# A change to a kernel

A Trainium2 kernel in raw Bass for eight cores. Each change is traced through the code before it is run; then its result is given, and at the end why.

## The inputs

From the reference program:

~~~python
D_MODEL = 1024
BATCH = 8
SEQ = 8192
DEPTH = 1
N_META = 16
BLOCK = 128
PAD = BLOCK - N_META
HG_HEADS = 4
HG_K = 128
HG_V = 128
HG_KW = HG_HEADS * HG_K
HG_VW = HG_HEADS * HG_V
SUB = 16
ATT_HEADS = 8
ATT_KV_HEADS = 2
HEAD_DIM = 64
ATT_QW = ATT_HEADS * HEAD_DIM
ATT_KVW = ATT_KV_HEADS * HEAD_DIM
WINDOW = 128
ROPE_THETA = 10000.0
N_BRANCH = 2
D_FF = ((-(-8 * D_MODEL // 3) + 255) // 256) * 256
EPS = 1e-5
ALPHA = (2.0 * DEPTH) ** 0.25
BETA = (8.0 * DEPTH) ** -0.25
SPLIT_SIZES = (HG_KW, HG_KW, HG_VW, HG_VW, ATT_QW, ATT_KVW, ATT_KVW, N_BRANCH * D_MODEL)
IN_W = sum(SPLIT_SIZES)
kernel_name = "hgrn2_swa_sink_hybrid_deepnorm"
def setup_inputs(seed: int = 0) -> dict:
    key = jax.random.key(seed)
    ks = jax.random.split(key, 18)
    f32 = jnp.float32
    nrm = lambda k, shape, s: jax.random.normal(k, shape, f32) * s
    return {
        "x": nrm(ks[0], (BATCH, SEQ, D_MODEL), 1.0),
        "meta_tokens": nrm(ks[1], (N_META, D_MODEL), 1.0),
        "ln_emb_g": 1.0 + nrm(ks[2], (D_MODEL,), 0.02),
        "ln_emb_b": nrm(ks[3], (D_MODEL,), 0.02),
        "w_in": nrm(ks[4], (DEPTH, D_MODEL, IN_W), D_MODEL ** -0.5),
        "hg_lower_bounds": nrm(ks[5], (DEPTH + 1, HG_KW), 0.1),
        "hg_norm_g": 1.0 + nrm(ks[6], (DEPTH, HG_V), 0.02),
        "attn_sinks": nrm(ks[7], (DEPTH, ATT_HEADS), 0.5),
        "w_branch_hg": nrm(ks[8], (DEPTH, HG_VW, D_MODEL), HG_VW ** -0.5),
        "w_branch_attn": nrm(ks[9], (DEPTH, ATT_QW, D_MODEL), ATT_QW ** -0.5),
        "w_out": nrm(ks[10], (DEPTH, D_MODEL, D_MODEL), BETA * D_MODEL ** -0.5),
        "ln1_g": 1.0 + nrm(ks[11], (DEPTH, D_MODEL), 0.02),
        "ln1_b": nrm(ks[12], (DEPTH, D_MODEL), 0.02),
        "w_ffn_in": nrm(ks[13], (DEPTH, D_MODEL, 2 * D_FF), D_MODEL ** -0.5),
        "w_ffn_out": nrm(ks[14], (DEPTH, D_FF, D_MODEL), BETA * D_FF ** -0.5),
        "ln2_g": 1.0 + nrm(ks[15], (DEPTH, D_MODEL), 0.02),
        "ln2_b": nrm(ks[16], (DEPTH, D_MODEL), 0.02),
    }
~~~

## The kernel

This version passes the check below. Parts that the changes do not touch are left out, as marked.

~~~python
import math
import numpy as np
import concourse.bass as bass
import concourse.mybir as mybir
from concourse.bass_utils import run_bass_kernel_spmd
F32 = mybir.dt.float32
BF16 = mybir.dt.bfloat16
U32 = mybir.dt.uint32
AF = mybir.ActivationFunctionType
ALU = mybir.AluOpType
D = 1024
SEQ = 8192
NTILES = SEQ // 128 + 1
N_META = 16
# ... lines 15 to 22 left out
NT = SEQ // 128
NG = NT // 4
# ... lines 25 to 35 left out
class Sems:
    def __init__(self, nc):
        s = nc.alloc_semaphore
        self.tr, self.mp, self.qf, self.s1 = s("pe_tr"), s("pe_meta"), s("pe_qf"), s("pe_s1")
        self.fa, self.v, self.hg = s("pe_fa"), s("pe_v"), s("pe_hg")
        self.fx, self.fy, self.pv = s("pe_fx"), s("pe_fy"), s("pe_pv")
        self.fo, self.fst = s("pe_fo"), s("pe_fst")
        self.gk, self.br, self.s5 = s("pe_gate"), s("pe_branch"), s("pe_wout")
# ... lines 44 to 56 left out
        self.ss, self.og, self.ao = s("dve_ss"), s("dve_og"), s("dve_ao")
# ... lines 58 to 69 left out
        self.hT = [s("d_hT%d" % i) for i in range(4)]
# ... lines 71 to 73 left out
        self.ogT, self.wq, self.rt = s("d_ogT"), s("d_wq"), s("d_rt")
        self.wg = [s("d_wg%d" % i) for i in range(2)]
        self.wb = [s("d_wb%d" % i) for i in range(2)]
        self.wst, self.rs = s("d_wst"), [s("d_rs%d" % i) for i in range(2)]
# ... lines 78 to 85 stand in the diff
        self.h1s = [s("d_h1s%d" % i) for i in range(3)]
        self.hA = [s("d_hA%d" % i) for i in range(4)]
# ... lines 88 to 106 left out
def build():
# ... lines 108 to 113 left out
    meta = din("meta", [N_META, D])
# ... lines 115 to 134 left out
    amask = din("amask", [128, 128], U32)
# ... lines 136 to 139 left out
    wgb_d = dint("wgb_bf", [8, 128, 3072], BF16)
# ... lines 141 to 166 left out
    qd = sb.many("qd", [128, 4, 4, 128], BF16, 2)
    kd = sb.many("kd", [128, 4, 4, 128], BF16, 2)
    am = sb("am", [128, 128], U32)
# ... lines 170 to 192 left out
    wq = sb("wq", [128, 2048], BF16)
    hT = sb.many("hT", [128, 8, 512], BF16, 3)
    ogT = sb.many("ogT", [128, 4, 512], BF16, 2)
    aoT = sb.many("aoT", [128, 4, 512], BF16, 2)
    wg = sb.many("wg", [128, 2048], BF16, 2)
    wb = sb.many("wb", [128, 1024], BF16, 2)
# ... lines 199 to 204 left out
    flat = lambda t: t[:].rearrange("p a b -> p (a b)")
    x0 = [xA[0][:], xA[1][:], flat(ogT[1]).bitcast(F32), flat(aoT[1]).bitcast(F32)]
# ... lines 207 to 212 stand in the diff
    h1b = sb.many("h1b", [128, D], BF16, 8)
    hA = sb.many("hA", [128, 8, 512], BF16, 2)
# ... lines 215 to 225 left out
    ps = nc.alloc_psum_tensor("ps", [128, 8, 512], F32)
    bank = lambda p, k: ps[:, 2 * p + k, :]
    pair = lambda p: ps[:, 2 * p:2 * p + 2, :].rearrange("p a b -> p (a b)")
    S = Sems(nc)
# ... lines 230 to 239 left out
    n_ln1 = lambda p: N_LN1 + p + 1
# ... lines 241 to 243 left out
    wide = [flat(hT[k]).bitcast(F32) for k in (1, 2)]
    mixb = [xB[:], flat(ogT[0]).bitcast(F32), flat(aoT[0]).bitcast(F32), wide[0][:, 0:D], wide[0][:, D:2 * D],
# ... lines 246 to 251 left out
    def tensor(e):
        def mm8(o, left, right):
            for c in range(8):
                i = e.matmul(o, left(c), right(c), start=(c == 0), stop=(c == 7))
            return i
# ... lines 257 to 270 left out
        def meta_kv():
            wait_cast(C_AKV, C_AKV + 1)
            e.wait_ge(S.tm0, 16)
            mm8(ps[M0:M1, 7, 0:256], lambda c: hTm[:, c, :], lambda c: wakv[:, c, :]).then_inc(S.mp, 1)
        def meta_f(h):
# ... lines 276 to 279 left out
            mm8(ps[:, 6, 16 * h:16 * h + 16], lambda c: w[:, c * 256 + 128:c * 256 + 256], lambda c: hTm[:, c, :]).then_inc(S.mp, 1)
        def meta_state():
            wait_cast(C_V, C_V + 1)
            e.wait_ge(S.mD, 3)
            mm8(ps[M0:M1, 7, :], lambda c: hTm[:, c, :], lambda c: wv[:, c, :]).then_inc(S.mp, 1)
# ... lines 285 to 290 left out
        def qf(g, h):
# ... lines 292 to 294 left out
            else:
                e.wait_ge(S.wq, 16 * (4 * (g - 1) + h + 1))
            if h == 0:
                if g < 2:
                    e.wait_ge(S.htc, 4 * g + 4)
                else:
                    for s in range(4):
                        e.wait_ge(S.hT[s], 16 * (g - 1))
# ... lines 303 to 305 left out
            i.then_inc(S.qf, 1)
        def s1(t):
# ... lines 308 to 312 left out
            mm8(bank(p_s1(t), 1)[:, 0:256], hTs, lambda c: wakv[:, c, :]).then_inc(S.s1, 1)
        def vhg(t):
# ... lines 315 to 318 left out
            mm8(bank(P_VHG[s], 0), hTs, lambda c: wv[:, c, :]).then_inc(S.v, 1)
            mm8(bank(P_VHG[s], 1), hTs, lambda c: whg[:, c, :]).then_inc(S.hg, 1)
# ... lines 321 to 328 left out
        def fo(t):
# ... lines 330 to 341 left out
            i.then_inc(S.fo, 1)
        def fst(t):
# ... lines 344 to 347 left out
            i.then_inc(S.fst, 1)
        def scores(t, which, sem):
# ... lines 350 to 364 left out
            i.then_inc(sem, 1)
        def fx(t):
            e.wait_ge(S.qkT[t % 2], 16 * ((t + 1) // 2))
            if t > 1:
                e.wait_ge(S.ao, t - 1)
# ... lines 370 to 377 left out
        def pv(t):
# ... lines 379 to 382 left out
            if t == 1:
                e.wait_ge(S.sl, 32)
# ... lines 385 to 396 left out
        def gate(g, c, p):
            e.wait_ge(S.wg[c % 2], 16 * ((8 * g + c) // 2 + 1))
            w = wg[c % 2]
            for k in range(2):
                mm8(bank(p, k), lambda q: w[:, q * 256 + k * 128:q * 256 + (k + 1) * 128],
                    lambda q: hT[g % 3][:, q, :]).then_inc(S.gk, 1)
        def branch(g, c, p):
            e.wait_ge(S.wb[c % 2], 16 * ((8 * g + c) // 2 + 1))
            if c == 0:
                e.wait_ge(S.ogT, 16 * (4 * g + 4))
                e.wait_ge(S.ao, 4 * g + 4)
            for k, of in ((0, ogT), (1, aoT)):
                for h in range(4):
                    a = k * 512 + h * 128
                    i = e.matmul(bank(p, k), wb[c % 2][:, a:a + 128], of[g % 2][:, h, :], start=(h == 0), stop=(h == 3))
            i.then_inc(S.br, 1)
# ... lines 413 to 486 left out
        for G in range(1, NG):
# ... lines 488 to 558 left out
            gate(g, 6, P_G[6])
            gate_read(g, 5)
            if nxt:
                qf(G + 1, 2)
            pv(t)
            gate_read(g, 6)
            branch(g, 5, P_B[5])
            if nxt:
                qf_read(G + 1, 2)
            branch(g, 6, P_B[6])
            branch_read(g, 5)
            gate(g, 7, P_G[7])
# ... lines 571 to 574 left out
            branch(g, 7, P_B[7])
# ... lines 576 to 584 left out
            fo(t)
            fst(t)
# ... lines 587 to 589 left out
            if nxt:
                qf(G + 1, 3)
# ... lines 592 to 595 left out
                qf_read(G + 1, 3)
                s1(t + 4)
# ... lines 598 to 636 stand in the diff
        s5(t + 1, 1)
        gate_read(g, 7)
# ... lines 639 to 649 left out
        for E in range(NE):
            for s in range(4):
                e.wait_ge(S.hA[s], 32 * (E + 1))
            for j in range(NJ):
# ... lines 654 to 661 left out
                elif E > 0:
# ... lines 663 to 695 left out
    def scalar(e):
        act = e.activation
        v3 = lambda a: a.rearrange("p (c t) -> p c t", c=8)
        def cast_h(t):
# ... lines 700 to 702 left out
            elif t > 10:
                g, s = gs(t - 2)
                e.wait_ge(S.hT[s], 16 * (g - 1))
# ... lines 706 to 712 left out
        def copy_hT(t):
            g, s = gs(t)
            e.wait_ge(S.tr, t)
            e.copy(out=hT[g][:, :, s * 128:(s + 1) * 128], in_=v3(pair(2))).then_inc(S.htc, 1)
        def ex(t):
            a = 256 if t == 1 else 0
            e.wait_ge(S.fx, t)
            if t == 2:
                e.wait_ge(S.sl, 32)
# ... lines 722 to 731 left out
        def vb_thg(t):
            s = gs(t)[1]
            e.wait_ge(S.v, t)
            if t > 2:
                e.wait_ge(S.fst, t - 2)
            elif t == 2:
                e.wait_ge(S.mp, 7)
            e.copy(out=vb[t % 2][:], in_=bank(P_VHG[s], 0)).then_inc(S.vb, 1)
# ... lines 740 to 742 left out
            act(out=thg[:], in_=bank(P_VHG[s], 1), func=AF.Tanh, scale=0.5).then_inc(S.thg, 1)
        def squares(t):
            e.wait_ge(S.fo, t)
            if t > 1:
                e.wait_ge(S.ogT, 16 * (t - 1))
            for h in range(4):
                sl = slice(h * 128, (h + 1) * 128)
                i = act(out=og[:, sl], in_=ps[:, 7, sl], func=AF.Square, accum_out=ss[t % 2][:, h:h + 1])
            i.then_inc(S.sq, 1)
        def state(t):
            if t <= NT:
                e.wait_ge(S.tm, t)
                if t > 2:
                    e.wait_ge(S.fo, t - 2)
                e.copy(out=Rbf[t % 2][:], in_=Tst[:]).then_inc(S.rbf, 1)
        def gate(g, c, p):
            if 8 * g + c > 1:
                e.wait_ge(S.m12, 8 * g + c - 1)
            else:
                e.wait_ge(S.htc, 8)
            for k in range(2):
                e.wait_ge(S.gk, 2 * (8 * g + c) + k + 1)
                act(out=half(thG[c % 2], k), in_=bank(p, k), func=AF.Tanh, scale=0.5).then_inc(S.gt, 1)
        def mix(t, p):
# ... lines 767 to 772 left out
            if t == NT - 6:
                e.wait_ge(S.br, 8 * (NG - 1))
                e.wait_ge(S.gk, 16 * (NG - 1))
            if t == NT:
                e.wait_ge(S.mt, 8 * NG)
# ... lines 778 to 782 left out
        def tanh_qf(g, h):
            n = 4 * g + h
            e.wait_ge(S.qf, n + 1)
# ... lines 786 to 799 left out
        def denominators(t):
            e.wait_ge(S.pv, t)
            if t > 1:
                e.wait_ge(S.ao, t - 1)
# ... lines 804 to 832 left out
        for k in (0, 2):
# ... lines 834 to 853 left out
            if k == 0:
                e.wait_ge(S.snk, 32)
                for p in (64, 96):
                    act(out=snk[p:p + 1, :], in_=snk[p:p + 1, :], func=AF.Exp).then_inc(S.aset, 1)
# ... lines 858 to 861 left out
                for i in range(2):
                    e.copy(out=erow(EY[i], 96), in_=snk[96:97, :]).then_inc(S.aset, 1)
                e.copy(out=erow(EX[0], 64), in_=snk[64:65, :]).then_inc(S.aset, 1)
# ... lines 865 to 880 left out
        def first_h1(p):
            e.wait_ge(S.hn, n_ln1(p))
            if p == 0:
                e.wait_ge(S.dd, NT)
                e.wait_ge(S.s1, NT)
            e.copy(out=h1b[turn[p]][:], in_=h1[p % 3][:]).then_inc(S.h1b, 1)
        for G in range(NG):
            g = G - 1
            gates, nxt, norm = G > 0, G + 1 < NG, G + 2 < NG
            for s in range(4):
# ... lines 891 to 896 left out
                if gates:
                    if s == 3:
                        mix(t - 7, P_S5[0])
                    else:
                        c = (0, 3, 5)[s]
                        gate(g, c, P_G[c])
                squares(t)
                state(t + 1)
                if gates and s < 3:
                    c = (1, 4, 6)[s]
                    gate(g, c, P_G[c])
                if norm:
                    if s == 3:
# ... lines 910 to 917 stand in the diff
                if nxt:
# ... lines 919 to 931 left out
                if gates and s in (0, 2):
                    c = 2 if s == 0 else 7
# ... lines 934 to 945 stand in the diff
        def silu_c(J):
# ... lines 947 to 952 left out
        def cast_h1(E, p):
            k = turn[p % 8]
            e.wait_ge(S.hn, n_ln1(p))
            e.wait_ge(S.hA[k % 4], 32 * (E + 1))
            e.copy(out=h1b[k][:], in_=h1[p % 3][:]).then_inc(S.h1b, 1)
        e.preload_act_table_set(SET_S)
        e.wait_ge(S.og, NT)
        e.wait_ge(S.fst, NT)
        e.wait_ge(S.ta, NT)
        for E in range(NE):
# ... lines 963 to 985 left out
    def vector(e):
# ... lines 987 to 998 left out
        def ln_centre(n, b, G, r=slice(0, 128)):
            k = n % 2
            stt(out=b[r, :], in0=b[r, :], scalar=mv[k][r, 0:1], in1=G[r, :], op0=ALU.subtract, op1=ALU.mult).then_inc(S.dl, 1)
        def ln_scale(n, b, B, r=slice(0, 128)):
            k = n % 2
            e.wait_ge(S.pw, n)
            e.wait_ge(S.dl, 3 * n)
            stt(out=b[r, :], in0=b[r, :], scalar=rs[k][r, 0:1], in1=B[r, :], op0=ALU.mult, op1=ALU.add).then_inc(S.hn, 1)
# ... lines 1007 to 1012 left out
        def ln0_a(t):
            if t == 1:
                e.wait_ge(S.gemb, 32)
            ln0_stats(t)
            ln_centre(n_ln(t), x0[x_buf(t)[0]], Gemb)
        def ln0_b(t):
            ln_scale(n_ln(t), x0[x_buf(t)[0]], Bemb)
        def ln1_a(p):
            if p == 0:
# ... lines 1022 to 1027 stand in the diff
            A11, A12, A21, A22 = hA[0][:, 0:4, sl], hA[0][:, 4:8, sl], hA[1][:, 0:4, sl], hA[1][:, 4:8, sl]
            tt(out=sA[0][:, :, sl], in0=A11, in1=A22, op=ALU.add)
            tt(out=sA[1][:, :, sl], in0=A21, in1=A11, op=ALU.subtract)
            tt(out=sA[2][:, :, sl], in0=A11, in1=A12, op=ALU.add)
            tt(out=sA[3][:, :, sl], in0=A21, in1=A22, op=ALU.add)
            tt(out=sA[4][:, :, sl], in0=A12, in1=A22, op=ALU.subtract).then_inc(S.su, 1)
# ... lines 1034 to 1040 stand in the diff
                e.wait_ge(S.fo, t - 2)
            e.copy_predicated(out=A_sb[t % 2][:], mask=am[:].unsqueeze(1).to_broadcast([128, 4, 128]),
                              data=ps[:, 6, :].rearrange("p (h t) -> p h t", h=4)).then_inc(S.ap, 1)
        def swish(t):
# ... lines 1045 to 1047 left out
            stt(out=gn2[:], in0=thg[:], scalar=1.0, in1=bank(P_VHG[gs(t)[1]], 1), op0=ALU.add,
# ... lines 1049 to 1061 left out
        def add_state(t):
            T = Tst[:].rearrange("p h v -> p (h v)")
            e.wait_ge(S.fst, t)
# ... lines 1065 to 1071 left out
        def norm_o(t):
# ... lines 1073 to 1075 left out
            for h in range(4):
                sl = slice(h * 128, (h + 1) * 128)
                i = stt(out=og[:, sl], in0=ps[:, 7, sl], scalar=rsn[i2][:, h:h + 1], in1=gn2[:, sl], op0=ALU.mult,
                        op1=ALU.mult)
            i.then_inc(S.og, 1)
        def q_swish(g, h):
            q2 = th[h % 2][:, 0:512]
            e.wait_ge(S.th, 4 * g + h + 1)
            stt(out=q2, in0=q2, scalar=1.0, in1=bank(P_QF[h], 0), op0=ALU.add, op1=ALU.mult).then_inc(S.q2, 1)
# ... lines 1085 to 1088 left out
        def k_decay(g, h):
            e.wait_ge(S.ei, 4 * g + h + 1)
            if g > 1 and h == 0:
                e.wait_ge(S.fo, 4 * (g - 1))
                e.wait_ge(S.fst, 4 * (g - 1))
# ... lines 1094 to 1103 left out
        def attend(t):
# ... lines 1105 to 1109 left out
            if g > 1 and s == 0:
                e.wait_ge(S.br, 8 * (g - 1))
            tt(out=aoT[g % 2][:, :, s * 128:(s + 1) * 128].rearrange("p j (h q) -> p h j q", q=64),
               in0=ps[:, 4, :].rearrange("p (h j q) -> p h j q", h=2, j=4),
               in1=rd[:].rearrange("p (h j q) -> p h j q", h=2, j=4), op=ALU.mult).then_inc(S.ao, 1)
# ... lines 1115 to 1131 left out
        def merge(g, c, p):
            n = 8 * g + c
            e.wait_ge(S.gt, 2 * n + 2)
            e.wait_ge(S.br, n + 1)
            if n > 0:
                e.wait_ge(S.mt, n)
                if c == 0 and 0 < g < NG - 1:
# ... lines 1139 to 1158 left out
        ln0_a(1)
        ln0_b(1)
# ... lines 1161 to 1167 stand in the diff
        ln0_a(2)
        e.wait_ge(S.aset, 1)
# ... lines 1170 to 1226 left out
        tt(out=slo, in0=snk[64:65, :], in1=slo, op=ALU.subtract).then_inc(S.dset, 1)
# ... lines 1228 to 1247 left out
        for G in range(NG):
            g = G - 1
            gates, nxt, norm = G > 0, G + 1 < NG, G + 2 < NG
            for s in range(4):
                t = 4 * G + s + 1
                if gates and s == 3:
                    merge(g, 7, P_B[7])
                mask_A(t)
# ... lines 1256 to 1263 stand in the diff
                decay_state(t + 1)
# ... lines 1265 to 1277 stand in the diff
                    merge(g, (0, 3, 5)[s], P_B[(0, 3, 5)[s]])
                if nxt:
                    scan(G + 1, s)
                attend(t)
# ... lines 1282 to 1291 stand in the diff
                        q_decay(G + 1, s)
                        rope(t + 4)
                    else:
                        rope(t + 4)
                        q_decay(G + 1, s)
# ... lines 1297 to 1302 stand in the diff
                    e.wait_ge(S.fo, NT)
                    e.wait_ge(S.wso[0], 16 * (NU // 2))
                    e.wait_ge(S.wso[1], 16 * (NU // 2))
                    e.wait_ge(S.qkT[0], 16 * (NT // 2))
# ... lines 1307 to 1316 stand in the diff
            stt(out=z[:], in0=z[:], scalar=mv[k][:, 0:1], in1=G2[:], op0=ALU.subtract, op1=ALU.mult).then_inc(S.dl2, 1)
        def ln2_s(i):
# ... lines 1319 to 1322 left out
        for E in range(NE):
            for j in range(NJ):
                J = NJ * E + j
                a, b = tA[J % 2], tB[J % 2]
# ... lines 1327 to 1333 stand in the diff
                e.wait_ge(S.pr, 7 * J + 4)
                e.wait_ge(S.pb, J + 1)
# ... lines 1336 to 1352 left out
                if part == 0:
                    ln1_a(p)
                elif part == 1:
                    ln1_c(p)
                elif part == 2:
                    ln1_s(p)
            if E + 1 < NE:
                p = 8 * E + 14
                ln1_a(p)
                ln1_c(p)
                ln1_s(p)
# ... lines 1364 to 1393 left out
    def gpsimd(e):
        tt = e.tensor_tensor
        def power(n):
            e.wait_ge(S.ve, n)
            if n == 1:
                e.wait_ge(S.dset, 1)
            tt(out=rs[n % 2][:], in0=rs[n % 2][:], in1=cneg[:, 0:1], op=ALU.pow).then_inc(S.pw, 1)
# ... lines 1401 to 1410 left out
        def scale_branch(h):
            e.wait_ge(S.xbh, 16 * (h + 1))
            if h == 0:
                e.wait_ge(S.dset, 4)
                e.wait_ge(S.qf, 4)
# ... lines 1416 to 1419 left out
        def select(E, h, p1, older, sem):
# ... lines 1421 to 1424 left out
            if sem is not None:
                i.then_inc(sem, 1)
# ... lines 1427 to 1467 left out
        def add_mix(p):
            t = tile1(p)
            e.wait_ge(S.hl[p % 3], 16 * (p // 3 + 1))
            if p % 8 == 0:
                for k in range(2):
                    e.wait_ge(S.rs[k], 8 * (p + 8))
            e.dma_start(out=h1[p % 3][:], in_=rows(r_d, t), accum_op=ALU.add).then_inc(S.ha[p % 3], 16)
# ... lines 1475 to 1483 left out
        e.wait_ge(S.gemb, 32)
# ... lines 1485 to 1488 left out
        power(2)
        power(3)
        cast_qf(1)
        power(4)
        cast_qf(2)
        power(5)
# ... lines 1495 to 1501 left out
        power(6)
        cast(C_V, flat(wv), w_v)
        power(7)
# ... lines 1505 to 1510 left out
        power(8)
        rotate(4)
        power(9)
        affine(7)
        affine(8)
        for G in range(NG):
            g = G - 1
            gates, nxt, norm = G > 0, G + 1 < NG, G + 2 < NG
            for s in range(4):
# ... lines 1520 to 1522 left out
                if nxt and not norm and s == 3:
                    for p in range(3):
                        add_mix(p)
                mask_x(t)
                mask_y(t)
                if gates and s == 1:
# ... lines 1529 to 1539 stand in the diff
                    for k in ((0,), (1, 2))[s % 2]:
                        cast_ffn(u // 4, k)
# ... lines 1542 to 1557 left out
                elif G == 1 and s < 3:
                    for k in range(4 * s - 4, 4 * s):
                        cast(C_O + k, wo[:, k, :], w_o[:, k * 1024:(k + 1) * 1024])
# ... lines 1561 to 1578 stand in the diff
            tt(out=gT[J % NJ][:, 512:1024], in0=tC[J % 2][:], in1=tB[J % 2][:], op=ALU.mult).then_inc(S.g2, 1)
        def power2(i):
# ... lines 1581 to 1583 left out
        e.wait_ge(S.ogT, 16 * NT)
        e.wait_ge(S.pv, NT)
        for E in range(NE):
            for j in range(NJ):
# ... lines 1588 to 1596 left out
                elif E > 0:
                    power2(8 * E - 1)
                p, part = step(E, j - 1)
                if part == 0:
                    power(n_ln1(p))
                if E + 1 < NE and j in (9, 12, 15, 18, 21):
                    add_mix(8 * E + 11 + (j - 9) // 3)
            gated(J)
            if E + 1 < NE:
                power(n_ln1(8 * E + 14))
            for i8 in range(8):
# ... lines 1608 to 1610 left out
                if E + 1 < NE and i8 == 0:
                    power(n_ln1(8 * E + 15))
                if E + 2 < NE and 3 < i8 < 7:
                    add_mix(8 * (E + 2) + i8 - 4)
    def sync(e):
        load = lambda o, i, sem: e.dma_start(out=o, in_=i).then_inc(sem, 16)
        turned = lambda o, i, sem: e.dma_start_transpose(out=o, in_=i).then_inc(sem, 16)
# ... lines 1618 to 1653 left out
        def turn_k(t):
            g, s = gs(t)
            e.wait_ge(S.dd, 4 * g + 4)
            if t > 2:
                e.wait_ge(S.fst, t - 2)
            elif t == 2:
                e.wait_ge(S.mp, 7)
            turned(ktok[t % 2][:], kd[g % 2][:, s, :, :].rearrange("p h t -> p (h t)"), S.kt[t % 2])
        def turn_og(t):
# ... lines 1663 to 1667 left out
            if g > 1 and s == 0:
                e.wait_ge(S.br, 8 * (g - 1))
            turned(ogT[g % 2][:, :, s * 128:(s + 1) * 128], og[:], S.ogT)
        def turn_h(t):
            g, s = gs(t)
            e.wait_ge(S.hbf, t)
            if g > 2:
                e.wait_ge(S.gk, 16 * (g - 2))
            turned(hT[g % 3][:, :, s * 128:(s + 1) * 128], hbf[t % 2][:], S.hT[s])
        def load_wq(n):
            g, h = n // 4 + 1, n % 4
            if g < NG:
                e.wait_ge(S.qf, 4 * g + h)
                if n == 0:
                    e.wait_ge(S.qs, 64)
                load(wq[:], wqf_d[h], S.wq)
        def load_wg(n):
            if n < 8 * NG:
                if n < 8:
                    wait_cast(C_G + 3 * (n % 8), C_G + 3 * (n % 8) + 3)
                if n > 1:
                    e.wait_ge(S.gk, 2 * n - 2)
                else:
                    e.wait_ge(S.qf, 4)
                    e.wait_ge(S.qs, 64)
                load(wg[n % 2][:], wgb_d[n % 8, :, 0:2048], S.wg[n % 2])
        def load_wb(n):
            if n < 8 * NG:
                if n < 8:
                    wait_cast(C_G + 3 * (n % 8), C_G + 3 * (n % 8) + 3)
                if n > 1:
                    e.wait_ge(S.br, n - 1)
# ... lines 1700 to 1705 stand in the diff
        def load_wst(u):
            if u < NU:
                if u > 0:
                    e.wait_ge(S.ws, u)
                load(wst[:].rearrange("p b n -> p (b n)"), w_fi[u // 4, :, u % 4, :], S.wst)
        def store_wso(u):
            if 0 <= u < NU:
                e.wait_ge(S.ws, u + 1)
                load(wfi_d[u // 4, :, u % 4, 0:640], wso[u % 2][:].rearrange("p b n -> p (b n)"), S.wso[u % 2])
        def store_branch(h):
            for cc in range(4):
                c = 4 * h + cc
                load(wgb_d[c, :, 2048:2560].rearrange("p (h n) -> p h n", h=4),
                     mT[:, 4 * h:4 * h + 4, cc * 128:(cc + 1) * 128], S.wbs)
        def load_branch(h):
            e.wait_ge(S.bsc, 2 * h) if h else e.wait_ge(S.mA, 1)
            load(xB[:], w_bh[h], S.xbh)
        def load_h(p):
            if p < 8 * NE:
                if p > 2:
                    e.wait_ge(S.h1s[p % 3], 16 * (p // 3))
                    e.wait_ge(S.h1b, p - 2)
                else:
                    if p == 0:
                        e.wait_ge(S.hbf, NT)
                        for k in range(4):
                            e.wait_ge(S.hs[k], 16 * max(x_buf(t)[1] for t in range(1, NT + 1) if x_buf(t)[0] == k))
                            e.wait_ge(S.hT[k], 16 * (NG - 2))
                load(h1[p % 3][:], rows(h_d, tile1(p)), S.hl[p % 3])
        def store_h1(p):
            e.wait_ge(S.hn, n_ln1(p))
            load(rows(h_d, tile1(p)), h1[p % 3][:], S.h1s[p % 3])
        def turn_h1(p):
            E, k = p // 8, turn[p % 8]
            e.wait_ge(S.h1b, p + 1)
            if p == 0:
                e.wait_ge(S.s1, NT)
                e.wait_ge(S.dd, NT)
                e.wait_ge(S.qk, NT)
                for i in range(2):
                    e.wait_ge(S.qkT[i], 16 * (NT // 2))
            elif p % 8 == 0:
                e.wait_ge(S.pr, 7 * NJ * E)
                e.wait_ge(S.su, 4 * E)
            turned(hA[k // 4][:, :, (k % 4) * 128:(k % 4 + 1) * 128], h1b[k][:], S.hA[k % 4])
        def load_wr(J):
            if J < NJ * NE:
                if J > 2:
                    e.wait_ge(S.pr, 7 * (J - 2))
                for a in range(2):
                    q = (2 * J + a) % 6
                    load(wr[q][:].rearrange("p c m n -> p (c m n)"),
                         wfi_d[J % NJ, :, 2 * a:2 * a + 2, :].rearrange("p c n -> p (c n)"), S.wr[q])
        def load_hr(i):
# ... lines 1760 to 1763 left out
            load(hr[i % 3][:], rows(h_d, i + 1), S.hr[i % 3])
        def store_out(i):
            e.wait_ge(S.hn2, i + 1)
            load(rows(out, i), zb[i % 2][:], S.o[i % 2])
        load_x(1)
        load(Gemb[:], bc(ln_emb_g), S.gemb)
        load(Bemb[:], bc(ln_emb_b), S.gemb)
        load_x(2)
# ... lines 1772 to 1780 stand in the diff
        e.wait_ge(S.mA, 1)
        turned(hTm[:], hm[M0:M1, :], S.tm0)
# ... lines 1783 to 1791 left out
        load(wqf_d[0], wq[:], S.qs)
# ... lines 1793 to 1795 left out
        for h in range(1, 4):
            wait_cast(C_QF[h], C_QF[h] + 1)
            load(wqf_d[h], wq0[h] if h == 3 else wq0[h][:], S.qs)
# ... lines 1799 to 1813 left out
        for i in range(2):
            load(EY[i][97:98, :, :], EX[0][64:65, :, :], S.sl)
# ... lines 1816 to 1818 left out
        for G in range(NG):
            g = G - 1
            gates, nxt, norm = G > 0, G + 1 < NG, G + 2 < NG
            n = 8 * g
            for s in range(4):
# ... lines 1824 to 1827 left out
                if G == 1 and s == 0:
                    load_wb(0)
                if gates and s == 0 and G > 1:
                    store_mix(t - 5)
                if gates and s == 1:
                    load_wg(n + 4)
                if gates and s == 3:
# ... lines 1835 to 1843 stand in the diff
                if gates and s == 3:
                    load_wb(n + 9)
                if gates and s == 1:
                    load_wb(n + 4)
# ... lines 1848 to 1850 left out
                if gates:
                    if s == 3:
                        store_mix(t - 7)
                    else:
                        load_wg(n + (2, 5, 7)[s])
                if s < 3:
                    load_x(t + 9)
                if gates and s < 3:
                    load_wg(n + (3, 6, 8)[s])
                if G == 1 and s == 0:
                    load_wb(1)
# ... lines 1862 to 1866 left out
                    turn_k(t + 1)
# ... lines 1868 to 1875 stand in the diff
                    load_wq(4 * G + 1)
                    load_wb(2)
                    load_wb(3)
                if G == 0 and s == 0:
                    load_branch(2)
                elif G == 0 and s == 1:
                    load_wg(0)
                elif G == 0 and s == 2:
                    load_wg(1)
# ... lines 1885 to 1894 left out
                if gates and s < 3 and not (G == 1 and s == 0):
                    load_wb(n + (2, 5, 7)[s])
                    load_wb(n + (3, 6, 8)[s])
                if gates and s == 3:
                    store_mix(t - 5)
                if G == 0 and s > 1:
                    e.wait_ge(S.bsc, 8)
# ... lines 1902 to 1913 stand in the diff
                    load(B1[:], bc(ln1_b), S.gb)
# ... lines 1915 to 1928 stand in the diff
        e.wait_ge(S.tm, NT)
        e.wait_ge(S.ap, NT)
# ... lines 1931 to 1948 stand in the diff
            done = []
            for j in range(NJ + 2):
                J = NJ * E + j
                if 0 < j <= NJ:
                    load_wr(J + 2)
                if E > 0 and j == 2:
                    store_out(8 * E - 1)
                if E == 0:
                    if j == 0:
# ... lines 1958 to 1960 left out
                        e.wait_ge(S.mt, 8 * NG)
                    if 0 < j <= NJ // 2:
                        for k in range(2 * j - 2, 2 * j):
                            load(wfo[:, k, :], wfo_d[k], S.wfo)
                    if j == 13:
                        load(G2[:], bc(ln2_g), S.gb)
                        load(B2[:], bc(ln2_b), S.gb)
# ... lines 1968 to 1970 left out
                if part == 2:
                    store_h1(p)
                p, part = step(E, j - 2)
                if part == 2:
                    load_h(p + 3)
            if E + 1 < NE:
                for p in range(8 * E + 8, 8 * E + 14):
                    turn_h1(p)
                store_h1(8 * E + 14)
                turn_h1(8 * E + 14)
                load_h(8 * E + 17)
# ... lines 1982 to 1999 left out
def _const_tables():
# ... lines 2001 to 2008 left out
    amask = (s[:, None] <= s[None, :]).astype(np.uint32)
    return rope_t, amask
def _in_maps(inputs, cores):
    rope_t, amask = _const_tables()
# ... lines 2013 to 2031 left out
    lb = np.asarray(inputs["hg_lower_bounds"], dtype=np.float32)
# ... lines 2033 to 2061 left out
~~~

## The check

Each version is built for the chip and then run in the instruction-level simulator with its race detector on. The run must end, and the outputs must be finite and agree with the reference within bounds. A version can fail by a data race, a semaphore race, a deadlock, NaN or inf, wrong values, a read of memory that it has not written, or a refusal by the build. The simulator fills memory that was never written with NaN and refuses most reads of bytes that still belong to an earlier tile.

## Change 1, to the kernel above

~~~diff
--- before.py
+++ after.py
@@ -78,8 +78,9 @@
         self.wso = [s("d_wso%d" % i) for i in range(2)]
         self.cv = [s("d_cv%d" % i) for i in range(4)]
         self.qs, self.xbh, self.wbs = s("d_qs"), s("d_xbh"), s("d_wbs")
-        self.gemb, self.meta, self.hgc = s("d_gemb"), s("d_meta"), s("d_hgc")
-        self.am, self.snk, self.sl = s("d_am"), s("d_snk"), s("d_sl")
+        self.gemb, self.meta, self.hgc = s("d_gemb"), s("d_meta"), s("d_hgc_am")
+        self.snk, self.sl = s("d_snk"), s("d_sl")
+        self.lg, self.lb = s("d_last_gate"), s("d_last_branch")
         self.tm0 = s("d_meta_transposes")
         self.hl = [s("d_hl%d" % i) for i in range(3)]
         self.ha = [s("d_ha%d" % i) for i in range(3)]
@@ -207,6 +208,9 @@
     ident, hm = thG[0][:, 0:128], thG[1]
     snk, kdm = m12, A_sb[0]
     wq0 = [wq, wg[0], wg[1], flat(mT)[:, 0:2048]]
+    wgl = [wg[0][:], wg[1][:], wq[:], kd[0][:].rearrange("p a b c -> p (a b c)"), wg[0][:], wg[1][:], wq[:], wg[0][:]]
+    qd0 = qd[0][:].rearrange("p a b c -> p (a b c)")
+    wbl = [wb[0][:], wb[1][:], qd0[:, 0:1024], qd0[:, 1024:2048], wb[0][:], wb[1][:], wb[0][:], wb[1][:]]
     sb = Place(nc, shared_end)
     G1, B1 = sb("G1", [128, D], F32), sb("B1", [128, D], F32)
     h1 = sb.many("h1", [128, D], F32, 3)
@@ -598,39 +602,59 @@
             s5_read(t - 5)
             s5(t - 4, P_S5[3])
         g, t = NG - 1, 4 * NG - 3
+        def last_gate(c, p):
+            sem, n = ((S.wg[0], 4 * g + 1), (S.wg[1], 4 * g + 1), (S.wq, 4 * g + 1), (S.lg, 1), (S.wg[0], 4 * g + 2),
+                      (S.wg[1], 4 * g + 2), (S.wq, 4 * g + 2), (S.wg[0], 4 * g + 3))[c]
+            e.wait_ge(sem, 16 * n)
+            w = wgl[c]
+            for k in range(2):
+                mm8(bank(p, k), lambda q: w[:, q * 256 + k * 128:q * 256 + (k + 1) * 128],
+                    lambda q: hT[g % 3][:, q, :]).then_inc(S.gk, 1)
+        def last_branch(c, p):
+            sem, n = ((S.wb[0], 4 * g + 1), (S.wb[1], 4 * g + 1), (S.lb, 2), (S.lb, 2), (S.wb[0], 4 * g + 2),
+                      (S.wb[1], 4 * g + 2), (S.wb[0], 4 * g + 3), (S.wb[1], 4 * g + 3))[c]
+            e.wait_ge(sem, 16 * n)
+            if c == 0:
+                e.wait_ge(S.ogT, 16 * (4 * g + 4))
+                e.wait_ge(S.ao, 4 * g + 4)
+            for k, of in ((0, ogT), (1, aoT)):
+                for h in range(4):
+                    a = k * 512 + h * 128
+                    i = e.matmul(bank(p, k), wbl[c][:, a:a + 128], of[g % 2][:, h, :], start=(h == 0), stop=(h == 3))
+            i.then_inc(S.br, 1)
         s5_read(t - 4)
-        gate(g, 0, 0)
+        last_gate(0, 0)
         s5_read(t - 1)
-        gate(g, 1, 1)
+        last_gate(1, 1)
         e.wait_ge(S.ao, NT)
-        branch(g, 0, 2)
+        last_branch(0, 2)
         e.wait_ge(S.og, NT)
         e.wait_ge(S.ta, NT)
-        branch(g, 1, 3)
+        last_branch(1, 3)
         gate_read(g, 0)
-        gate(g, 2, 0)
+        last_gate(2, 0)
         gate_read(g, 1)
-        branch(g, 2, 1)
+        last_branch(2, 1)
         branch_read(g, 0)
-        gate(g, 3, 2)
+        last_gate(3, 2)
         branch_read(g, 1)
-        gate(g, 4, 3)
+        last_gate(4, 3)
         gate_read(g, 2)
-        branch(g, 3, 0)
+        last_branch(3, 0)
         branch_read(g, 2)
-        branch(g, 4, 1)
+        last_branch(4, 1)
         gate_read(g, 3)
-        gate(g, 5, 2)
+        last_gate(5, 2)
         gate_read(g, 4)
-        gate(g, 6, 3)
+        last_gate(6, 3)
         branch_read(g, 3)
-        branch(g, 5, 0)
+        last_branch(5, 0)
         branch_read(g, 4)
-        branch(g, 6, 1)
+        last_branch(6, 1)
         gate_read(g, 5)
-        gate(g, 7, 2)
+        last_gate(7, 2)
         gate_read(g, 6)
-        branch(g, 7, 3)
+        last_branch(7, 3)
         branch_read(g, 5)
         s5(t, 0)
         branch_read(g, 6)
@@ -910,8 +934,8 @@
                         cast_h(t + 7)
                 if gates and s == 3:
                     mix(t - 6, P_S5[1])
-                if not nxt:
-                    first_h1(2 * s)
+                if not nxt and s > 0:
+                    first_h1(2 * s - 2)
                 if nxt:
                     tanh_qf(G + 1, s)
                 e.preload_act_table_set(SET_L)
@@ -934,12 +958,16 @@
                     gate(g, c, P_G[c])
                     if nxt:
                         values(t + 4)
-                if not nxt:
-                    first_h1(2 * s + 1)
+                if not nxt and s > 0:
+                    first_h1(2 * s - 1)
         g = NG - 1
         mix(NT - 4, P_S5[3])
         for c in range(8):
             gate(g, c, (0, 1, 0, 2, 3, 2, 3, 2)[c])
+            if c == 0:
+                first_h1(6)
+            elif c == 3:
+                first_h1(7)
         for k in range(4):
             mix(NT - 3 + k, k)
         Q = lambda J, k: ps[:, 4 * (J % 2) + k, :]
@@ -1022,6 +1050,10 @@
                 e.wait_ge(S.gb, 32)
             e.wait_ge(S.ha[p % 3], 16 * (p // 3 + 1))
             ln_stats(n_ln1(p), h1[p % 3], G1, eps=EPS / (ALPHA * ALPHA))
+        def ln1_c(p):
+            ln_centre(n_ln1(p), h1[p % 3], G1)
+        def ln1_s(p):
+            ln_scale(n_ln1(p), h1[p % 3], B1)
         def half_sums(E, s):
             e.wait_ge(S.hA[s], 32 * (E + 1))
             sl = slice(s * 128, (s + 1) * 128)
@@ -1034,7 +1066,7 @@
         def mask_A(t):
             e.wait_ge(S.fa, t)
             if t == 1:
-                e.wait_ge(S.am, 16)
+                e.wait_ge(S.hgc, 32)
             elif t == 2:
                 e.wait_ge(S.mD, 17)
             else:
@@ -1161,7 +1193,7 @@
         e.wait_ge(S.meta, 32)
         ln_stats(2, xB, Gemb, meta_rows)
         ln_centre(2, xB, Gemb, meta_rows)
-        e.wait_ge(S.hgc, 16)
+        e.wait_ge(S.hgc, 32)
         ts(out=lbw[:, 8:9], in0=lbw[:, 8:9], scalar1=0.5, scalar2=None, op0=ALU.mult).then_inc(S.dset, 1)
         tt(out=cC2[:], in0=lbw[:, 0:4], in1=lbw[:, 4:8], op=ALU.subtract).then_inc(S.dset, 1)
         ln_scale(2, xB, Bemb, meta_rows)
@@ -1256,8 +1288,8 @@
                 swish(t)
                 if norm:
                     ln0_stats(t + 8)
-                elif not nxt:
-                    ln1_a(2 * s)
+                elif not nxt and s > 0:
+                    ln1_a(2 * s - 1)
                 if gates and s == 1:
                     merge(g, 2, P_B[2])
                 add_state(t)
@@ -1265,13 +1297,13 @@
                 mean_o(t)
                 if norm:
                     ln_centre(n_ln(t + 8), x0[x_buf(t + 8)[0]], Gemb)
-                elif not nxt:
-                    ln_centre(n_ln1(2 * s), h1[(2 * s) % 3], G1)
+                elif not nxt and s > 0:
+                    ln1_c(2 * s - 1)
                 norm_o(t)
                 if norm:
                     ln0_b(t + 8)
-                elif not nxt:
-                    ln_scale(n_ln1(2 * s), h1[(2 * s) % 3], B1)
+                elif not nxt and s > 0:
+                    ln1_s(2 * s - 1)
                 if nxt:
                     q_swish(G + 1, s)
                 if gates and s < 3:
@@ -1282,10 +1314,9 @@
                 if gates and s < 3:
                     merge(g, (1, 4, 6)[s], P_B[(1, 4, 6)[s]])
                 if not nxt:
-                    p = 2 * s + 1
-                    ln1_a(p)
-                    ln_centre(n_ln1(p), h1[p % 3], G1)
-                    ln_scale(n_ln1(p), h1[p % 3], B1)
+                    ln1_a(2 * s)
+                    ln1_c(2 * s)
+                    ln1_s(2 * s)
                 if nxt:
                     k_decay(G + 1, s)
                     if gates and s in (0, 2):
@@ -1297,6 +1328,11 @@
         g = NG - 1
         for c in range(8):
             merge(g, c, (2, 3, 1, 0, 1, 0, 1, 3)[c])
+            if c == 1:
+                ln1_a(7)
+                ln1_c(7)
+            elif c == 2:
+                ln1_s(7)
             if c in (2, 3, 5, 6):
                 if c == 2:
                     e.wait_ge(S.hg, NT)
@@ -1307,10 +1343,6 @@
                     e.wait_ge(S.qkT[1], 16 * (NT // 2))
                 half_sums(0, (2, 3, 5, 6).index(c))
         Q = lambda J, k: ps[:, 4 * (J % 2) + k, :]
-        def ln1_c(p):
-            ln_centre(n_ln1(p), h1[p % 3], G1)
-        def ln1_s(p):
-            ln_scale(n_ln1(p), h1[p % 3], B1)
         def ln2_c(i):
             e.wait_ge(S.dl2, 3 * i + 2)
             z, k = zb[i % 2], 2 + i % 2
@@ -1327,7 +1359,7 @@
                 if E == 0 and j == 0:
                     e.wait_ge(S.ogT, 16 * NT)
                     e.wait_ge(S.pv, NT)
-                if E == 0 and j == 12:
+                if E == 0 and j == 11:
                     e.wait_ge(S.gk, 16 * NG)
                     for k in range(2):
                         e.wait_ge(S.rs[k], 8 * NT)
@@ -1529,11 +1561,11 @@
                     merge(g, 2)
                 if norm:
                     power(n_ln(t + 8))
-                elif not nxt:
-                    power(n_ln1(2 * s))
+                elif not nxt and s > 0:
+                    power(n_ln1(2 * s - 1))
                 norm_o(t)
-                if not nxt and s > 0:
-                    add_mix(2 * s + 2)
+                if not nxt and s > 1:
+                    add_mix(2 * s)
                 u = 8 * (G - 2) + 2 * s
                 if 1 < G and u < NU:
                     weight_sums(u)
@@ -1561,18 +1593,22 @@
                 if nxt:
                     rotate(t + 4)
                 else:
-                    power(n_ln1(2 * s + 1))
-                    add_mix(2 * s + 3)
+                    power(n_ln1(2 * s))
+                    if s > 0:
+                        add_mix(2 * s + 1)
         for c in range(8):
             merge(NG - 1, c)
-            if c == 3:
-                add_mix(10)
+            if c == 1:
+                power(n_ln1(7))
+            elif c in (3, 5):
+                add_mix(8 + c // 4)
+        add_mix(10)
         def gated(J):
             e.wait_ge(S.slc, J + 1)
             e.wait_ge(S.b2, J + 1)
             if J % NJ == 0 and J > 0:
                 e.wait_ge(S.out, 8 * (J // NJ))
-            if J == 12:
+            if J == 11:
                 e.wait_ge(S.gk, 16 * NG)
                 for k in range(2):
                     e.wait_ge(S.rs[k], 8 * NT)
@@ -1700,6 +1736,23 @@
                 else:
                     e.wait_ge(S.wbs, 128)
                 load(wb[n % 2][:], wgb_d[n % 8, :, 2048:3072], S.wb[n % 2])
+        def load_gate(c):
+            g = NG - 1
+            if c == 2:
+                e.wait_ge(S.qf, 4 * NG)
+            elif c == 3:
+                e.wait_ge(S.fo, 4 * g)
+                e.wait_ge(S.fst, 4 * g)
+            else:
+                e.wait_ge(S.gk, 16 * g + (2, 4, 6, 10)[c - 4])
+            load(wgl[c], wgb_d[c, :, 0:2048], (S.wq, S.lg, S.wg[0], S.wg[1], S.wq, S.wg[0])[c - 2])
+        def load_branch_last(c):
+            g = NG - 1
+            if c < 4:
+                e.wait_ge(S.fo, 4 * g)
+            else:
+                e.wait_ge(S.br, 8 * g + (1, 2, 5, 6)[c - 4])
+            load(wbl[c], wgb_d[c, :, 2048:3072], (S.lb, S.lb, S.wb[0], S.wb[1], S.wb[0], S.wb[1])[c - 2])
         def store_mix(t):
             e.wait_ge(S.mx, t)
             load(rows(r_d, t), mix_buf(t), S.rs[t % 2])
@@ -1772,9 +1825,9 @@
         load(xB[M0:M1, :], meta, S.meta)
         load(rt[M0:M1, :], rope_t[PAD:128, :], S.meta)
         load(lbw[:], hg_c, S.hgc)
+        load(am[:], amask, S.hgc)
         load_x(3)
         load_x(4)
-        load(am[:], amask, S.am)
         for p in (64, 96):
             load(snk[p:p + 1, :], sinks, S.snk)
         store_h(1)
@@ -1835,9 +1888,8 @@
                     load_wg(n + 9)
                 if t > 1:
                     copy_v(t + 1)
-                if not nxt:
-                    if s > 0:
-                        load_h(2 * s + 2)
+                if not nxt and s > 0:
+                    store_h1(2 * s - 2)
                 if norm and s == 3:
                     turn_h(t + 5)
                     turn_h(t + 6)
@@ -1868,8 +1920,9 @@
                 turn_og(t)
                 if norm:
                     store_h(t + 8)
-                elif not nxt:
-                    store_h1(2 * s)
+                elif not nxt and s > 0:
+                    store_h1(2 * s - 1)
+                    load_h(2 * s + 1)
                 if G == 0 and s < 2:
                     load_branch(2 * s + 1)
                 if G == 1 and s == 0:
@@ -1902,12 +1955,16 @@
                     store_branch(s - 2)
                 if norm and s == 3:
                     turn_h(t + 8)
-                if not nxt:
-                    load_h(2 * s + 3)
-                    store_h1(2 * s + 1)
-                    if s > 0:
-                        turn_h1(2 * s - 2)
-                        turn_h1(2 * s - 1)
+                if not nxt and s == 1:
+                    load_gate(2)
+                    load_gate(3)
+                elif not nxt and s == 2:
+                    load_branch_last(2)
+                    load_branch_last(3)
+                if not nxt and s > 0:
+                    turn_h1(2 * s - 2)
+                    load_h(2 * s + 2)
+                    turn_h1(2 * s - 1)
                 if G == NG - 2 and s == 0:
                     e.wait_ge(S.hn, N_LN1)
                     load(G1[:], bc(ln1_g), S.gb)
@@ -1915,14 +1972,21 @@
                 if G == NG - 2 and s == 1:
                     for p in range(3):
                         load_h(p)
-        n = 8 * (NG - 1)
         store_mix(NT - 4)
+        store_h1(6)
+        load_gate(4)
         turn_h1(6)
-        load_wg(n + 2)
+        load_gate(5)
+        load_branch_last(4)
+        load_h(9)
+        load_branch_last(5)
+        load_gate(6)
+        store_h1(7)
         turn_h1(7)
-        load_wg(n + 3)
-        load_wb(n + 2)
-        load_wb(n + 3)
+        load_gate(7)
+        load_branch_last(6)
+        load_h(10)
+        load_branch_last(7)
         e.wait_ge(S.fo, NT)
         e.wait_ge(S.fst, NT)
         e.wait_ge(S.ao, NT)
@@ -1931,18 +1995,8 @@
         e.wait_ge(S.wso[0], 16 * (NU // 2))
         e.wait_ge(S.wso[1], 16 * (NU // 2))
         wait_cast(C_FF + 3 * NJ - 4, C_FF + 3 * NJ)
-        load_wg(n + 4)
-        load_h(10)
-        load_wr(0)
-        load_wb(n + 4)
-        load_wg(n + 5)
-        load_wb(n + 5)
-        load_wr(1)
-        load_wg(n + 6)
-        load_wb(n + 6)
-        load_wg(n + 7)
-        load_wb(n + 7)
-        load_wr(2)
+        for J in range(3):
+            load_wr(J)
         for k in range(4):
             store_mix(NT - 3 + k)
         for E in range(NE):
~~~

### Trace

1. Hunks in order.
- Sems: `S.am` goes, and `S.hgc` now counts the `lbw` and `am` loads. `S.lg` and `S.lb` are new.
- build: `wgl` and `wbl` name weight slots, adding `wq`, `kd[0]` and two halves of `qd[0]`.
- tensor tail: `last_gate`/`last_branch` replace `gate`/`branch` for g=15. Banks are unchanged.
- scalar: `first_h1` runs one slot later; 6 and 7 move behind tail gates 0 and 3.
- vector: `ln1_c`/`ln1_s` move up, LN1 tiles shift, tile 7 goes into the merge tail, and a wait moves from j 12 to 11.
- gpsimd: `power` and `add_mix` are re-placed, and J 12 becomes 11.
- sync: `load_gate` and `load_branch_last` are new; `am` loads earlier; h1 stores, loads and turns shift; the tail is reordered.

2. `S.hgc`. `load(lbw[:], hg_c, S.hgc)` and `load(am[:], amask, S.hgc)` add 16 each. The Trainium skill's DMA page warns that with two DMAs in flight on one semaphore, an intermediate value names neither. Is a wait of 16 left? Both printed waits, in `mask_A(1)` and before the `lbw` scaling, ask for 32, the full sum. Both loads are issued before `load_x(3)` with nothing behind them needed, so the wait can be met.

3. Gate weight counts, g=15, NT=64, NG=16. In G=15, n=112; `load_wg(n+8)`=120 at s=2 and `load_wg(n+9)`=121 at s=3 put c=0 and c=1 in place. Load 120 is the 61st on `wg[0]`, matching 4g+1=61; load 121 matches for `wg[1]`. `load_wq` runs only when n//4+1<16, hence 60 loads, and the last `qf` indeed waits 16*60. The c=2 load is number 61 and c=6 is 62. c=4, 5, 7 are `wg[0]` 62, `wg[1]` 62, `wg[0]` 63. All equal `last_gate`'s table.

4. Branch counts. `load_wb` 120 and 121 give 61 on each slot. c=4,6 are `wb[0]` 62 and 63; c=5,7 are `wb[1]` 62 and 63. c=2 and c=3 share `S.lb`, and both readers wait 32, so neither load can pass for the other.

5. Overwrites of slots.
- `wq`: c=2 waits `S.qf` 64, every qf matmul. c=6 waits gk 16g+6, gate 2 done, its only later reader.
- `wg[0]`: c=4 waits gk +2 (gate 0), c=7 gk +10 (gates 0 to 4). `wg[1]`: c=5 waits +4 (gate 1).
- `wb`: waits br +1, +2, +5, +6 mean branches 0, 1, 4, 5 done. Those are the previous readers of slots 0, 1, 0, 1.
PE matmuls complete in program order by the Trainium skill's TensorE page, so these counts stand for the earlier ones too.

6. `kd[0]` and `qd[0]` as weight slots. Each slot is 4*4*128=2048 bf16, the shape of one gate load or two branch loads. Group 15 is odd and uses index 1; group 14, tiles 57 to 60, is the last on index 0. `load_gate(3)` waits `S.fo` 60 and `S.fst` 60. The transposed read by `turn_k` ends before `fst`, and `k_decay` reuses the buffer on the same 4*(g-1) counts. `load_branch_last(2)` waits fo 60; the bodies of `fo` and `fA` are left out, but fo consumes the masked product of `fA`, so it follows it. No g=16 decay writes there.

7. Does the second-phase layout land on these slots while they hold weights? `sb = Place(nc, shared_end)` overlays, but `shared_end` and the order are left out.
- `load_wr` now follows `load_gate(7)` (gates 0 to 4 done) and `load_branch_last(7)` (branches 0 to 5 done) on the issuing queue, so it trails the readers of `kd[0]` and `qd[0]`.
- `wfo` waits `mt` 8*NG. Gated tiles from J=11 wait `gk` 16*NG, one earlier than before, which suits `wq` living until gate 6.
- `half_sums` begins after merge 2, when branch 3 may still read `qd[0]`. The printed lines do not show which buffer its wait on `S.fo` NT is for. This stays the open risk.

8. h1 ring on sync for G=15.
- s=1: store 0, store 1, load 3, turn 0, load 4, turn 1.
- s=2: store 2, store 3, load 5, turn 2, load 6, turn 3.
- s=3: stores 4 and 5, loads 7 and 8, turns 4 and 5.
- Tail: store 6, turn 6, load 9, store 7, turn 7, load 10.
Each number occurs once. `load_h(p)` needs stores up to p-3 and `h1b` p-2: load 3 needs store 0 and cast 0; load 8 needs store 5 and `h1b` 6; load 10 needs store 7 and `h1b` 8. All come earlier.

9. The other engines. Vector LN1 order is 0; 1,2; 3,4; 5,6; 7. gpsimd `power` has the same order. `add_mix` gives 0,1,2 in G=14, then 3; 4,5; 6,7; 8 at c=3, 9 at c=5 (8+5//4=9), then 10. Scalar casts are 0,1; 2,3; 4,5; 6; 7. Thus the monotone `ve`, `pw`, `dl`, `hn` and `h1b` counts still name the right tile.

10. Deadlock in the loop? At s=1 sync waits `hn` for tile 1, which vector makes after `norm_o`; gpsimd's `power` stands before its own `norm_o`. `load_h(4)` needs `first_h1(1)` at scalar's end of s=1, whose weight loads were all issued above on sync. At s=2 `ln1_a(3)` needs `add_mix(3)`, which needs `load_h(3)` from s=1. `add_mix(6)` at s=3 needs `load_h(6)` from the end of s=2. No cycle closes.

11. Deadlock in the tail? Sync's `store_h1(7)` waits vector's `ln1_s(7)`, after merge 2 and gpsimd's `power(7)`, itself after merge 1. Merge 2 needs gate 2 and branch 2, whose weights were loaded in the loop. Vector's first `half_sums` may need `turn_h1(7)`, hence `first_h1(7)` behind scalar gate 3. Gate 3 needs `kd[0]`, loaded at s=1, and merges up to 1; `ln1_s(7)` precedes `half_sums`. Before `turn_h1(7)` sync waits only for gates 0 to 2, branches 0 and 1 and early h1 steps. Later `load_gate(7)` needs gate 4, loaded already; `load_branch_last(6)` needs branch 4, loaded already. PE's gate 7 and branches 6 and 7 follow those loads.

12. Operands. The new weights are SBUF bf16 views from partition 0 with unit inner steps, legal for matmul and DMA. The net semaphore growth is one; the full count cannot be formed from the printed lines.

13. Weighing. Counts, slot releases and queue orders close. The riskiest new access is branch 3's read of `qd[0]` beside `half_sums`; its load is released by `e.wait_ge(S.fo, 4 * g)`, but the later overlay is unprinted. No printed line shows a failure, so the forecast is a pass, with a data race as the main alternative.

Verdict before the run: it passes the check (chance of passing: 69 in 100).

### Result

The version passed the check. It also gave the right result on a Trainium2 chip.

## Why change 1 passed

A near version failed with a semaphore race:

~~~text
SemaphoreRace: DVE (I-26636) waits for semaphore $223 d_hgc_am >= 16, which can be met by SP (I-38518) (incremented it to 16) and also by SP (I-38521) (incremented it to 32): on hardware the wait may pass after either.
~~~

From that version to this one:

~~~diff
--- before.py
+++ after.py
@@ -1194,5 +1194,5 @@
         ln_stats(2, xB, Gemb, meta_rows)
         ln_centre(2, xB, Gemb, meta_rows)
-        e.wait_ge(S.hgc, 16)
+        e.wait_ge(S.hgc, 32)
         ts(out=lbw[:, 8:9], in0=lbw[:, 8:9], scalar1=0.5, scalar2=None, op0=ALU.mult).then_inc(S.dset, 1)
         tt(out=cC2[:], in0=lbw[:, 0:4], in1=lbw[:, 4:8], op=ALU.subtract).then_inc(S.dset, 1)
@@ -1826,7 +1826,7 @@
         load(rt[M0:M1, :], rope_t[PAD:128, :], S.meta)
         load(lbw[:], hg_c, S.hgc)
+        load(am[:], amask, S.hgc)
         load_x(3)
         load_x(4)
-        load(am[:], amask, S.hgc)
         for p in (64, 96):
             load(snk[p:p + 1, :], sinks, S.snk)
@@ -1973,5 +1973,4 @@
                     for p in range(3):
                         load_h(p)
-        n = 8 * (NG - 1)
         store_mix(NT - 4)
         store_h1(6)
~~~

The place that could most easily have broken is the shared semaphore `S.hgc`. The change drops `S.am` and lets two sync loads, `load(lbw[:], hg_c, S.hgc)` and `load(am[:], amask, S.hgc)`, each add 16 to one count. Neither load waits for the other, so a value of 16 does not say which of them has landed. The Trainium skill's DMA page gives the rule: with two DMAs in flight on one semaphore, only the full sum shows that all the data is there.

The version holds because both printed waits ask for that sum: `e.wait_ge(S.hgc, 32)` before the `lbw` scaling, and the same wait in `mask_A(1)`.

The near version still had `e.wait_ge(S.hgc, 16)` before the scaling. Its message names that wait on DVE, `d_hgc_am >= 16`, and the two SP increments, to 16 and to 32, that could meet it. Raising the wait to 32 removes the ambiguity. Moving the `am` load ahead of `load_x(3)` does not order the two loads; it only issues the second one sooner, now that the early wait needs it. The removed `n = 8 * (NG - 1)` has no printed use after it in the new tail.

The trace in hindsight. Step 2 decided it: both waits take the full 32, which is exactly what the near version lacked. One list in step 11 is too short: before `turn_h1(7)` sync also waits on `S.mx` in `store_mix(NT - 4)`, so its "only" is not exact, though the conclusion of that step held.

The pass settles, for the simulator, the doubt left open in step 7 about `half_sums` beside branch 3's read of `qd[0]`, and the semaphore total in step 12. The correct chip run is separate evidence about the result there. Step 6 rested on left-out bodies of `fo` and `fA`; step 7 rested on the unprinted layout after `shared_end`.

To carry over. When a change merges two DMA loads onto one semaphore, check that every wait on it, the earliest one included, asks for the sum of both increments, unless the increment it leaves out is ordered after that wait or after the increment it counts; issuing the loads close together does not order them.
